# A change to a kernel

A Trainium2 kernel in Tile. Each change is traced through the code before it is run; then its result is given, and at the end why.

## The inputs

From the reference program:

~~~python
D_MODEL = 1024
BATCH = 1
SEQ = 1024
DEPTH = 1
N_MEM = 256
D_MIX = D_MODEL
ML_HEADS = 4
ML_DH = D_MIX // 2 // ML_HEADS
ML_W = ML_HEADS * ML_DH
ML_CHUNK = 64
CONV_W = 4
FX_HEADS = 8
FX_DH = (D_MIX - ML_W) // FX_HEADS
FX_W = FX_HEADS * FX_DH
Q_BLOCK = 128
X_HEADS = 4
X_DH = D_MODEL // X_HEADS
D_FF = 4 * D_MODEL
EPS = 1e-6
IN_SIZES = (2 * ML_W, ML_W, ML_W, ML_HEADS, ML_HEADS, FX_W, FX_W, FX_W, FX_HEADS)
IN_COLS = 4 * ML_W + 2 * ML_HEADS + 3 * FX_W + FX_HEADS
kernel_name = "hymba_mlstm_fox_hybrid"
_drawn_inputs = setup_inputs
def setup_inputs(seed: int = 0) -> dict:
    key = jax.random.key(seed)
    ks = jax.random.split(key, 24)
    f32 = jnp.float32
    def w(k, shape, fan_in):
        return jax.random.normal(k, shape, f32) * (fan_in ** -0.5)
    def gain(k, shape):
        return 1.0 + 0.1 * jax.random.normal(k, shape, f32)
    def small(k, shape):
        return 0.01 * jax.random.normal(k, shape, f32)
    return {
        "x": jax.random.normal(ks[0], (BATCH, SEQ, D_MODEL), f32),
        "mem": jax.random.normal(ks[1], (BATCH, N_MEM, D_MODEL), f32),
        "ln1": gain(ks[2], (DEPTH, D_MODEL)),
        "w_in": w(ks[3], (DEPTH, D_MODEL, IN_COLS), D_MODEL),
        "ml_conv_w": w(ks[4], (DEPTH, CONV_W, 2 * ML_W), CONV_W),
        "ml_conv_b": small(ks[5], (DEPTH, 2 * ML_W)),
        "ml_b_i": small(ks[6], (DEPTH, ML_HEADS)),
        "ml_b_f": 3.0 + 0.1 * jax.random.normal(ks[7], (DEPTH, ML_HEADS), f32),
        "ml_norm": gain(ks[8], (DEPTH, ML_W)),
        "fx_b_f": 3.0 + 0.1 * jax.random.normal(ks[9], (DEPTH, FX_HEADS), f32),
        "w_out": w(ks[10], (DEPTH, D_MIX, D_MODEL), D_MIX),
        "ln_x": gain(ks[11], (DEPTH, D_MODEL)),
        "ln_mem": gain(ks[12], (DEPTH, D_MODEL)),
        "w_xq": w(ks[13], (DEPTH, D_MODEL, D_MODEL), D_MODEL),
        "w_xkv": w(ks[14], (DEPTH, D_MODEL, 2 * D_MODEL), D_MODEL),
        "w_xo": w(ks[15], (DEPTH, D_MODEL, D_MODEL), D_MODEL),
        "ln2": gain(ks[16], (DEPTH, D_MODEL)),
        "w_ff1": w(ks[17], (DEPTH, D_MODEL, D_FF), D_MODEL),
        "w_ff2": w(ks[18], (DEPTH, D_FF, D_MODEL), D_FF),
        "ln_f": gain(ks[19], (D_MODEL,)),
    }
def setup_inputs(seed=0):
    import zlib
    import numpy as np
    out = dict(_drawn_inputs(seed))
    spreads = {}
    factors = {'ml_conv_b': 8.0,
     'ml_b_i': 64.0,
     'ml_b_f': 30.192,
     'fx_b_f': 31.696,
     'ln_x': 5.23,
     'ln_mem': 3.704}
    for name, (base, spread) in spreads.items():
        noise = np.random.default_rng([zlib.crc32(name.encode()), seed]).standard_normal(out[name].shape)
        drawn = base * np.exp(spread * noise) if base else spread * noise
        out[name] = __import__('jax').numpy.asarray(drawn.astype(out[name].dtype))
    for name, factor in factors.items():
        out[name] = (out[name] * factor).astype(out[name].dtype)
    return out
~~~

## The kernel

This version passes the check below.

~~~python
from contextlib import ExitStack
import numpy as np
import concourse.bass as bass
import concourse.tile as tile
from concourse import mybir
from concourse._compat import with_exitstack
F32 = mybir.dt.float32
F32R = mybir.dt.float32r
AF = mybir.ActivationFunctionType
ALU = mybir.AluOpType
PSUM = bass.MemoryType.PSUM
DRAM = bass.MemoryType.DRAM
P = 128
T = 1024
TH = 512
D = 1024
KT = D // P
NM = 256
MLH = 4
FXH = 8
FXD = 64
XH = 4
DFF = 4096
KX = 1
CA, CB = {0: (2, 2), 1: (1, 2), 2: (1, 4)}[KX]
EPS = 1e-6
BIG = 1e30
def log1p_poly(degree=11):
    n = 400
    t = np.cos(np.pi * (np.arange(n) + 0.5) / n)
    x = (t + 1) / 2
    c = np.polynomial.chebyshev.Chebyshev.fit(x, np.log1p(x) / x, degree - 1, domain=[0, 1])
    return [float(v) for v in c.convert(kind=np.polynomial.Polynomial).coef[::-1]]
@with_exitstack
def hybrid_layer(ctx: ExitStack, tc: tile.TileContext, a: dict, out: bass.AP):
    nc = tc.nc
    v, s, g = nc.vector, nc.scalar, nc.gpsimd
    pool = ctx.enter_context(tc.tile_pool(name="sb", bufs=1))
    psum = ctx.enter_context(tc.tile_pool(name="ps", bufs=1, space=PSUM))
    dram = ctx.enter_context(tc.tile_pool(name="dr", bufs=1, space=DRAM))
    count = [0]
    def name(tag):
        count[0] += 1
        return f"{tag}_{count[0]}"
    def sb(tag, shape, bufs, dt=F32):
        return pool.tile(shape, dt, tag=tag, name=name(tag), bufs=bufs)
    def act(dt=F32R):
        return sb("act", [P, 8, TH], 6, dt)
    BUFS = dict(a=1, b=2, c=2, d=2, e=2, f=2, p=2, y=1)
    def w4(shape=(P, 1024), dt=F32):
        t = sb("w4", [P, 1024], 9, dt)[: shape[0]]
        return t.rearrange("p (a b) -> p a b", b=shape[2]) if len(shape) == 3 else t
    def z4():
        return sb("z4", [P, T + 3], 2)
    def w2(tag, n=512, dt=F32, p=P):
        return sb("r_" + tag, [P, 512], BUFS[tag], dt)[:p, :n]
    def col(tag, n=1, bufs=3):
        return sb("c_" + tag, [P, 8], bufs)[:, :n]
    def ps_tile(tag, bufs, width=512):
        return psum.tile([P, width], F32, tag=tag, name=name(tag), bufs=bufs)
    def sc():
        return ps_tile("sc", 2, 1024)
    def tp():
        return ps_tile("tp", 2)
    def ov_():
        return ps_tile("ov", 1)
    turn = [0]
    banks = ["tp", "mm", "tp"]
    def mm():
        tag = banks[turn[0] % len(banks)]
        turn[0] += 1
        return ps_tile(tag, 1 if tag == "mm" else 2)
    def const(n, shape, dt=F32):
        return pool.tile(shape, dt, tag=n, name=n, bufs=1)
    load = nc.sync.dma_start
    ones = const("ones", [P, 1])
    g.memset(ones, 1.0)
    ident = const("ident", [P, P])
    g.memset(ident, 1.0)
    g.affine_select(out=ident, in_=ident, pattern=[[-1, P]], compare_op=ALU.is_equal, fill=0.0, base=0, channel_multiplier=1)
    BF16 = mybir.dt.bfloat16
    identb = const("identb", [P, P], BF16)
    v.tensor_copy(identb, ident)
    causal = const("causal", [P, P], BF16)
    g.memset(causal, 0.0)
    g.affine_select(out=causal, in_=causal, pattern=[[-1, P]], compare_op=ALU.is_ge, fill=-BIG, base=0, channel_multiplier=1)
    half = const("half", [P, 8])
    g.memset(half, -0.5)
    vec = const("vec", [P, a["vec"].shape[1]])
    def split(hi, lo, src, scale=None):
        if scale is None:
            s.activation(hi, src, AF.Copy)
            v.tensor_tensor(out=lo, in0=src, in1=hi.bitcast(F32), op=ALU.subtract)
        else:
            s.activation(hi, src, AF.Copy, scale=scale)
            v.scalar_tensor_tensor(out=lo, in0=src, scalar=scale, in1=hi.bitcast(F32), op0=ALU.mult, op1=ALU.subtract)
    aid = [v]
    spare = {}
    def rotate(*tags):
        spare[tags] = spare.get(tags, -1) + 1
        return w2(tags[spare[tags] % len(tags)])
    def weights(src, n=1024):
        return weight_parts(weight_load(src, n))
    def weight_load(src, n=1024):
        raw = sb("wr", [P, 1024], 2)[:, :n]
        load(raw, src)
        return raw
    def weight_parts(raw):
        n = raw.shape[1]
        hi = sb("wh", [P, 1024], 3, F32R)[:, :n]
        lo = sb("wl", [P, 1024], 3, F32R)[:, :n]
        parts = 2 if aid[0] is g else 1
        for i in range(parts):
            c = slice(i * n // parts, (i + 1) * n // parts)
            s.activation(hi[:, c], raw[:, c], AF.Copy)
        for i in range(parts):
            c = slice(i * n // parts, (i + 1) * n // parts)
            aid[0].tensor_tensor(out=lo[:, c], in0=raw[:, c], in1=hi[:, c].bitcast(F32), op=ALU.subtract)
        return hi, lo
    def mm3(ps, w, x, first, last):
        nc.tensor.matmul(ps, w[1], x[0], start=first, stop=False)
        nc.tensor.matmul(ps, w[0], x[1], start=False, stop=False)
        nc.tensor.matmul(ps, w[0], x[0], start=False, stop=last)
    def both(pair, f):
        return f(pair[0]), f(pair[1])
    def rsqrt_cols(out_, sums, scale, n):
        var = col("var", n)
        v.tensor_scalar(out=var, in0=sums, scalar1=scale, scalar2=EPS, op0=ALU.mult, op1=ALU.add)
        y = col("y", n)
        g.tensor_tensor(out=y, in0=var, in1=half[:, :n], op=ALU.pow)
        t = col("t", n)
        v.tensor_tensor(out=t, in0=y, in1=y, op=ALU.mult)
        v.tensor_tensor(out=t, in0=t, in1=var, op=ALU.mult)
        v.tensor_scalar(out=t, in0=t, scalar1=-0.5, scalar2=1.5, op0=ALU.mult, op1=ALU.add)
        v.tensor_tensor(out=out_, in0=y, in1=t, op=ALU.mult)
    def spread(ps, cols, n):
        for t in range(n):
            nc.tensor.matmul(ps[:, t * P : (t + 1) * P], cols[:, t : t + 1].broadcast_to([P, P]), ident, start=True, stop=True)
    def sum_cols(ps, src, n):
        for t in range(n):
            nc.tensor.matmul(ps[:, t : t + 1], src[:, t * P : (t + 1) * P], ones, start=True, stop=True)
    def square_sum(acc, x, first, by=s, add=v):
        sq = acc if first else w2("c")[:, : x.shape[-1]]
        if by is s:
            s.activation(sq, x, AF.Square)
        else:
            by.tensor_tensor(out=sq, in0=x, in1=x, op=ALU.mult)
        if not first:
            add.tensor_tensor(out=acc, in0=sq, in1=acc, op=ALU.add)
    def rsqrt_row(acc, r, nt, parts=1):
        ps = ov_()
        for t in range(nt):
            for e in range(parts):
                at = (e * nt + t) * P
                nc.tensor.matmul(ps[:, t : t + 1], acc[:, at : at + P], ones, start=e == 0, stop=e == parts - 1)
        rsqrt_cols(r, ps[:, :nt], 1.0 / D, nt)
        rb = ov_()
        spread(rb, r, nt)
        return rb[:, : nt * P]
    def norm_spread(x):
        acc = w2("b")
        for k in range(KT):
            square_sum(acc, x[:, k], k == 0)
        return rsqrt_row(acc, col("r", 4), 4)
    def norm_split(x, gain, hi, lo):
        rb = norm_spread(x)
        for k in range(KT):
            h = w2("f")
            v.scalar_tensor_tensor(out=h, in0=x[:, k], scalar=vec[:, gain + k : gain + k + 1], in1=rb, op0=ALU.mult, op1=ALU.mult)
            split(hi[:, k], lo[:, k], h)
    row = const("row", [P, T])
    rcol = const("rcol", [P, 8])
    def proj(w, x, tiles, kn=KT, order=None, into=None):
        wv = both(w, lambda t: t.rearrange("p (k c) -> p k c", k=kn))
        for half, n in order or [(hf, n) for n in range(tiles) for hf in range(2)]:
            ps = mm() if into is None else into
            for k in range(kn):
                mm3(ps, both(wv, lambda t: t[:, k, n * P : (n + 1) * P]), both(x[half], lambda t: t[:, k]), k == 0, k == kn - 1)
            yield n, half, ps
    VEC = {}
    at = 0
    for n_, w_ in (("ln1", 8), ("ln_x", 8), ("ln_mem", 8), ("ln2", 8), ("ln_f", 8), ("conv_w", 32), ("conv_b", 8), ("ml_norm", 4), ("b_i", 1), ("b_f", 1)):
        VEC[n_] = at
        at += w_
    load(vec, a["vec"])
    kxd = dram.tile([XH, P, 2, 2, NM], F32, name="kxd")
    vxd = dram.tile([XH, P, 2, 2, NM], F32, name="vxd")
    hmd = dram.tile([P, 2, KT, NM], F32, name="hmd")
    row_m = const("row_m", [P, NM])
    rcol_m = const("rcol_m", [P, 2])
    def mem_prepare():
        acc = w2("b")
        for i in range(KT // 2):
            raw = w2("f")
            load(raw.rearrange("p (k c) -> p k c", k=2), a["mem"][:, 2 * i : 2 * i + 2])
            square_sum(acc, raw, i == 0)
            hi = w2("p", dt=F32R)
            for e in range(2):
                c = slice(e * NM, e * NM + NM)
                gain = vec[:, VEC["ln_mem"] + 2 * i + e :][:, 0:1]
                split(hi[:, c], raw[:, c].bitcast(F32R), raw[:, c], gain)
            for p_, t in enumerate((hi.bitcast(F32), raw)):
                load(hmd[:, p_, 2 * i : 2 * i + 2], t.rearrange("p (k c) -> p k c", k=2))
        s.activation(row_m, rsqrt_row(acc, rcol_m, 2, 2), AF.Copy)
    def mem_keys(hm, n):
        w = both(weights(a["w_xk"][n]), lambda t: t.rearrange("p (k c) -> p k c", k=KT))
        ps = mm()
        for k in range(KT):
            mm3(ps[:, :NM], both(w, lambda t: t[:, k]), (hm[:, 0, k], hm[:, 1, k]), k == 0, k == KT - 1)
        lo = w2("p", NM)
        with tc.high_priority():
            v.tensor_tensor(out=lo, in0=ps[:, :NM], in1=row_m, op=ALU.mult)
        hi = w2("p", NM, F32R)
        split(hi, lo.bitcast(F32R), lo)
        load(kxd[n // 2, :, 0, n % 2], hi.bitcast(F32))
        load(kxd[n // 2, :, 1, n % 2], lo)
    def mem_values(hm, hd):
        ws = [both(weights(a["w_xv"][hd, i]), lambda t: t.rearrange("p (k c) -> p k c", k=4)) for i in range(2)]
        for t in range(2):
            ps = mm()[:, :NM]
            for k in range(KT):
                x = (hm[:, 0, k, t * P : (t + 1) * P], hm[:, 1, k, t * P : (t + 1) * P])
                mm3(ps, x, both(ws[k // 4], lambda z: z[:, k % 4]), k == 0, k == KT - 1)
            o = w2("p", dt=F32R).rearrange("p (e c) -> p e c", e=2)
            with tc.high_priority():
                split(o[:, 0], o[:, 1], ps, rcol_m[:, t : t + 1])
            load(vxd[hd, :, :, t], o.bitcast(F32))
    xa = act(F32)
    xb = [w4((P, 2, TH)) for _ in range(4)]
    xs = [[xa[:, k] for k in range(KT)], [xb[k // 2][:, k % 2] for k in range(KT)]]
    h = [(act(), act()), (act(), act())]
    mv = (act(), act())
    def mv_sink(t, c, ps):
        split(mv[0][:, t, c * 256 : c * 256 + 256], mv[1][:, t, c * 256 : c * 256 + 256], ps, rcol[:, t : t + 1])
    def load_x(hf, i):
        for k in range(4 * i, 4 * i + 4):
            load(xs[hf][k], a["x"][:, k, hf * TH : hf * TH + TH])
    raws = []
    for i in range(2):
        raws.append(weight_load(a["w_mv"][0, i]))
        load_x(0, i)
    for i in range(2):
        load_x(1, i)
    wg_raw = z4()[:, : KT * 16].rearrange("p (k c) -> p k c", k=KT)
    load(wg_raw, a["w_gate"])
    accs = []
    ws = []
    tiles = []
    def cut_x(hf, i, by):
        for k in range(4 * i, 4 * i + 4):
            split(h[hf][0][:, k], h[hf][1][:, k], xs[hf][k], vec[:, VEC["ln1"] + k :][:, 0:1])
            if by is not None:
                square_sum(accs[hf], xs[hf][k], k == 0, by)
    def first_values(hf, i):
        for t in range(4):
            for k in range(4 * i, 4 * i + 4):
                x = both(h[hf], lambda z: z[:, k, t * P : (t + 1) * P])
                mm3(tiles[hf][t], x, both(ws[i], lambda z: z[:, k % 4]), k == 0, k == KT - 1)
    def factors(hf):
        s.activation(row[:, hf * TH : hf * TH + TH], rsqrt_row(accs[hf], rcol[:, 4 * hf : 4 * hf + 4], 4), AF.Copy)
    for hf in range(2):
        wide = sc()
        tiles.append([wide[:, 0:256], wide[:, 512:768], mm()[:, 0:256], mm()[:, 0:256]])
        accs.append(w2("b"))
    for i in range(2):
        cut_x(0, i, g)
        ws.append(both(weight_parts(raws[i]), lambda t: t.rearrange("p (k c) -> p k c", k=4)))
        first_values(0, i)
    factors(0)
    for i in range(2):
        cut_x(1, i, None)
    for t in range(4):
        mv_sink(t, 0, tiles[0][t])
    for i in range(2):
        first_values(1, i)
    for k in range(KT):
        square_sum(accs[1], xs[1][k], k == 0)
    factors(1)
    for t in range(4, 8):
        mv_sink(t, 0, tiles[1][t - 4])
    GW = 12
    wg = w4((P, KT, P), F32R)
    g.memset(wg.bitcast(F32), 0.0)
    for src, dst in ((slice(0, 4), 0), (slice(4, 16), 64)):
        n_ = src.stop - src.start
        split(wg[:, :, dst : dst + n_], wg[:, :, dst + 32 : dst + 32 + n_], wg_raw[:, :, src])
    lf = w4((GW, T))
    ii = w4((GW, T))
    for hf in range(2):
        ps = mm()
        for k in range(KT):
            for p_ in (1, 0):
                nc.tensor.matmul(ps, wg[:, k], h[hf][p_][:, k], start=k == 0 and p_ == 1, stop=k == KT - 1 and p_ == 0)
        sl = slice(hf * TH, hf * TH + TH)
        for dst, q, b in ((ii, 0, "b_i"), (lf, 64, "b_f")):
            t = w2("c", p=GW)
            s.activation(t, ps[q + 32 : q + 32 + GW], AF.Copy)
            v.tensor_tensor(out=t, in0=ps[q : q + GW], in1=t, op=ALU.add)
            v.tensor_tensor(out=t, in0=t, in1=row[:GW, sl], op=ALU.mult)
            v.tensor_scalar(out=dst[:, sl], in0=t, scalar1=vec[0:GW, VEC[b] : VEC[b] + 1], scalar2=None, op0=ALU.add)
    e = w4((GW, T))
    s.activation(e, lf, AF.Abs)
    s.activation(e, e, AF.Exp, scale=-1.0)
    poly = log1p_poly()
    q = w4((GW, T))
    v.tensor_scalar(out=q, in0=e, scalar1=poly[0], scalar2=poly[1], op0=ALU.mult, op1=ALU.add)
    v.tensor_tensor(out=q, in0=q, in1=e, op=ALU.mult)
    for c in poly[2:]:
        v.scalar_tensor_tensor(out=q, in0=q, scalar=c, in1=e, op0=ALU.add, op1=ALU.mult)
    v.scalar_tensor_tensor(out=lf, in0=lf, scalar=0.0, in1=q, op0=ALU.min, op1=ALU.subtract)
    on = w4((GW, T))
    g.memset(on, 1.0)
    cum = e
    v.tensor_tensor_scan(out=cum, data0=on, data1=lf, initial=0.0, op0=ALU.mult, op1=ALU.add)
    rel = q
    v.tensor_tensor(out=rel, in0=ii, in1=cum, op=ALU.subtract)
    run = ii
    v.tensor_tensor_scan(out=run[0:MLH], data0=rel[0:MLH], data1=rel[0:MLH], initial=0.0, op0=ALU.max, op1=ALU.max)
    top = lf
    v.tensor_tensor(out=top[0:MLH], in0=cum[0:MLH], in1=run[0:MLH], op=ALU.add)
    neg = on
    v.tensor_scalar(out=neg[0:MLH], in0=run[0:MLH], scalar1=-1.0, scalar2=None, op0=ALU.mult)
    rows = dram.tile([MLH, T], F32, name="rows")
    load(rows, neg[0:MLH])
    gcol = const("gcol", [P, 8, MLH])
    emc = const("emc", [P, 8, MLH])
    for dst, src in ((gcol, rel), (emc, top)):
        tps = ov_()
        for j in range(8):
            nc.tensor.transpose(tps[:, j * MLH : (j + 1) * MLH], src[0:MLH, j * P : (j + 1) * P], ident[:MLH, :MLH])
        s.activation(dst.rearrange("p a b -> p (a b)"), tps[:, : 8 * MLH], AF.Copy if dst is gcol else AF.Exp, scale=1.0 if dst is gcol else -1.0)
    decay = dram.tile([2, 2, GW, T], F32, name="decay")
    cut = (w4(dt=F32R)[:GW], w4(dt=F32R)[:GW])
    for sign in range(2):
        split(cut[0], cut[1], cum, 1.0 - 2.0 * sign)
        for p_ in range(2):
            load(decay[sign, p_], cut[p_].bitcast(F32))
    def token_major(w_src, sink, cs=(0, 1)):
        for c in cs:
            ws = [both(weights(w_src[c, i]), lambda t: t.rearrange("p (k c) -> p k c", k=4)) for i in range(2)]
            for t in range(8):
                hf, tt = divmod(t, 4)
                ps = mm()[:, 0:256]
                for k in range(KT):
                    x = both(h[hf], lambda z: z[:, k, tt * P : (tt + 1) * P])
                    mm3(ps, x, both(ws[k // 4], lambda z: z[:, k % 4]), k == 0, k == KT - 1)
                sink(t, c, ps)
    def conv_silu(n, hi, lo):
        w = weights(a["w_in"][n])
        z = z4()
        g.memset(z[:, 0:3], 0.0)
        for _, hf, ps in proj(w, h, 1):
            v.tensor_tensor(out=z[:, 3 + hf * TH : 3 + hf * TH + TH], in0=ps, in1=row[:, hf * TH : hf * TH + TH], op=ALU.mult)
        y = z4()[:, :T]
        cw = VEC["conv_w"] + 4 * n
        v.tensor_scalar(out=y, in0=z[:, 0:T], scalar1=vec[:, cw : cw + 1], scalar2=vec[:, VEC["conv_b"] + n : VEC["conv_b"] + n + 1], op0=ALU.mult, op1=ALU.add)
        for j in range(1, 4):
            v.scalar_tensor_tensor(out=y, in0=z[:, j : j + T], scalar=vec[:, cw + j : cw + j + 1], in1=y, op0=ALU.mult, op1=ALU.add)
        t = z[:, 0:T]
        s.activation(t, y, AF.Tanh, scale=0.5)
        v.scalar_tensor_tensor(out=y, in0=t, scalar=1.0, in1=y, op0=ALU.add, op1=ALU.mult)
        split(hi, lo, y, 0.5)
    mix = dram.tile([2, 2, P, KT, TH], F32, name="mix")
    def ml_head(hd, q, k, og):
        fac = col("fac", 8)
        nums = []
        dens = col("dens", 8)
        sqs = col("sqs", 8)
        for hf in range(2):
            nmb = w2("a")
            load(nmb, rows[hd : hd + 1, hf * TH : hf * TH + TH].broadcast_to([P, TH]))
            num = ov_()
            acc = w2("b")
            last = 4 * hf + 3
            for j in range(last + 1):
                d0 = max(0, j - 4 * hf)
                c0 = min(d0 * P, 256)
                if j % 2 == 0:
                    spp = sc()
                sp = spp[:, j % 2 * 512 : j % 2 * 512 + 512]
                ks = both(k, lambda z: z[:, j * P : (j + 1) * P])
                mm3(sp[:, c0:], ks, both(q, lambda z: z[:, hf * TH + c0 : hf * TH + TH]), True, True)
                wt = acc if j == 0 else w2("c")
                s.activation(wt[:, c0:], nmb[:, c0:], AF.Exp, bias=gcol[:, j, hd : hd + 1])
                if j >= 4 * hf:
                    n_ = d0 * P + P - c0
                    g.affine_select(out=wt[:, c0 : c0 + n_], in_=wt[:, c0 : c0 + n_], pattern=[[1, n_]], compare_op=ALU.is_ge, fill=0.0, base=c0 - d0 * P, channel_multiplier=-1)
                v.scalar_tensor_tensor(out=wt[:, c0:], in0=sp[:, c0:], scalar=float(P) ** -0.5, in1=wt[:, c0:], op0=ALU.mult, op1=ALU.mult)
                wh, wl = w2("d", dt=F32R), w2("e", dt=F32R)
                split(wh[:, c0:], wl[:, c0:], wt[:, c0:])
                if j:
                    g.tensor_tensor(out=acc[:, c0:], in0=wt[:, c0:], in1=acc[:, c0:], op=ALU.add)
                mm3(num[:, c0:], both(mv, lambda z: z[:, j, hd * P : (hd + 1) * P]), (wh[:, c0:], wl[:, c0:]), j == 0, j == last)
            nsb = w2("f")
            s.activation(nsb, num, AF.Copy)
            sq = w2("c")
            s.activation(sq, num, AF.Square)
            ps = sc()
            sum_cols(ps[:, 0:4], acc, 4)
            sum_cols(ps[:, 4:8], sq, 4)
            s.activation(dens[:, 4 * hf : 4 * hf + 4], ps[:, 0:4], AF.Abs)
            v.tensor_copy(sqs[:, 4 * hf : 4 * hf + 4], ps[:, 4:8])
            nums.append(nsb)
        v.tensor_tensor(out=dens, in0=dens, in1=emc[:, :, hd], op=ALU.max)
        rd = col("rd", 8)
        v.reciprocal(rd, dens)
        v.tensor_tensor(out=sqs, in0=sqs, in1=rd, op=ALU.mult)
        v.tensor_tensor(out=sqs, in0=sqs, in1=rd, op=ALU.mult)
        rsqrt_cols(fac, sqs, 1.0 / P, 8)
        v.tensor_tensor(out=fac, in0=fac, in1=rd, op=ALU.mult)
        for hf in range(2):
            fb = sc()[:, :TH]
            spread(fb, fac[:, 4 * hf : 4 * hf + 4], 4)
            y = nums[hf]
            v.scalar_tensor_tensor(out=y, in0=y, scalar=vec[:, VEC["ml_norm"] + hd : VEC["ml_norm"] + hd + 1], in1=fb, op0=ALU.mult, op1=ALU.mult)
            v.scalar_tensor_tensor(out=y, in0=og[:, hf * TH : hf * TH + TH], scalar=1.0, in1=y, op0=ALU.add, op1=ALU.mult)
            yh, yl = w2("y", dt=F32R), y.bitcast(F32R)
            split(yh, yl, y, 0.5)
            load(mix[hf, 0, :, hd], yh.bitcast(F32))
            load(mix[hf, 1, :, hd], yl.bitcast(F32))
    fqk = dram.tile([2, 2, 4, P, T], F32, name="fqk")
    def fx_project(which, n):
        w = weights(a["w_in"][12 + 4 * which + n])
        for _, hf, ps in proj(w, h, 1):
            lo = w2("p")
            v.scalar_tensor_tensor(out=lo, in0=ps, scalar=1.0 if which else FXD ** -0.5, in1=row[:, hf * TH : hf * TH + TH], op0=ALU.mult, op1=ALU.mult)
            hi = w2("p", dt=F32R)
            split(hi, lo.bitcast(F32R), lo)
            load(fqk[which, 0, n, :, hf * TH : hf * TH + TH], hi.bitcast(F32))
            load(fqk[which, 1, n, :, hf * TH : hf * TH + TH], lo)
    fv = []
    def fv_sink(t, c, ps):
        if c == 0:
            fv.append(w4((P, FXH, P), F32R))
        o = fv[t][:, 4 * c : 4 * c + 4]
        split(o[:, :, 0:FXD], o[:, :, FXD:], ps.rearrange("p (h c) -> p h c", h=4), rcol[:, t : t + 1])
    def ml_project(hd):
        q = (w4(dt=F32R), w4(dt=F32R))
        k = (w4(dt=F32R), w4(dt=F32R))
        conv_silu(hd, *q)
        conv_silu(MLH + hd, *k)
        og = w4()
        for _, hf, ps in proj(weights(a["w_in"][8 + hd]), h, 1):
            o = og[:, hf * TH : hf * TH + TH]
            v.tensor_tensor(out=o, in0=ps, in1=row[:, hf * TH : hf * TH + TH], op=ALU.mult)
            s.activation(o, o, AF.Tanh, scale=0.5)
        return q, k, og
    token_major(a["w_mv"], mv_sink, (1,))
    mem_prepare()
    ready = ml_project(0)
    for hd in range(MLH):
        ml_head(hd, *ready)
        if hd < MLH - 1:
            ready = ml_project(hd + 1)
        fx_project(0, hd)
        fx_project(1, hd)
    token_major(a["w_fv"], fv_sink)
    stacks = []
    for _ in range(2):
        t = act().rearrange("p a b -> p (a b)").rearrange("p (i c) -> p i c", i=4)
        g.memset(t[0:FXD, 2:4].bitcast(F32), 0.0)
        g.memset(t[32:34, 2].bitcast(F32), 1.0)
        g.memset(t[0:2, 3].bitcast(F32), 1.0)
        stacks.append(t)
    def fx_load(hd):
        n, e = divmod(hd, 2)
        hs = stacks[hd % 2]
        rng = slice(e * FXD, e * FXD + FXD)
        lo_, up = slice(0, FXD), slice(FXD, P)
        for rows_, i, which, part in ((lo_, 0, 0, 0), (up, 0, 0, 1), (lo_, 1, 1, 0), (up, 1, 1, 0), (up, 2, 0, 0), (up, 3, 1, 1)):
            load(hs[rows_, i].bitcast(F32), fqk[which, part, n, rng, :])
        for at_, i, sign in ((0, 2, 0), (32, 3, 1)):
            load(hs[at_ : at_ + 2, i].bitcast(F32), decay[sign, :, MLH + hd, :])
    def fx_scores(hd, hf):
        qs, kh, qs2, kl = (stacks[hd % 2][:, i] for i in range(4))
        pt = act(F32).rearrange("p a b -> p (a b)").rearrange("p (i c) -> p i c", i=4)
        for d in range(4):
            i = 4 * hf + d
            wid = (i + 1) * P
            it = slice(i * P, (i + 1) * P)
            mx, den, rden = col("mx"), col("den"), col("rden")
            sp = sc()
            for c0 in range(0, wid, 512):
                c1 = min(c0 + 512, wid)
                c2 = max(c1, c0 + 256)
                nc.tensor.matmul(sp[:, c0:c2], qs2[:, it], kl[:, c0:c2], start=True, stop=False)
                nc.tensor.matmul(sp[:, c0:c2], qs[:, it], kh[:, c0:c2], start=False, stop=c1 < wid)
            nc.tensor.matmul(sp[:, wid - P : wid], identb, causal, start=False, stop=True)
            v.tensor_reduce(out=mx, in_=sp[:, :wid], axis=mybir.AxisListType.X, op=ALU.max, negate=True)
            s.activation(pt[:, d, :wid], sp[:, :wid], AF.Exp, bias=mx, accum_out=den)
            v.reciprocal(rden, den)
            g.tensor_scalar(out=pt[:, d, :wid], in0=pt[:, d, :wid], scalar1=rden, scalar2=1.0, op0=ALU.mult, op1=ALU.mult)
        return pt
    def fx_values(hd, hf, pt, om):
        rng = slice(hd % 2 * FXD, hd % 2 * FXD + FXD)
        last = 4 * hf + 3
        ov = ov_()
        for j in range(last + 1):
            d0 = max(0, j - 4 * hf)
            c0 = min(d0 * P, 256)
            ps = tp()
            for d in range(d0, 4):
                nc.tensor.transpose(ps[:, d * P : (d + 1) * P], pt[:, d, j * P : (j + 1) * P], ident)
            ph, pl = w2("d", dt=F32R), w2("e", dt=F32R)
            if d0 == 3:
                g.memset(ph[:, 256:384].bitcast(F32), 0.0)
                g.memset(pl[:, 256:384].bitcast(F32), 0.0)
            split(ph[:, d0 * P :], pl[:, d0 * P :], ps[:, d0 * P :])
            vt = fv[j][:, hd]
            nc.tensor.matmul(ov[:, c0:], vt, pl[:, c0:], start=j == 0, stop=False)
            nc.tensor.matmul(ov[:, c0:], vt, ph[:, c0:], start=False, stop=j == last)
        t = w2("c")
        s.activation(t[0:FXD], ov[FXD:], AF.Copy)
        v.tensor_tensor(out=om[hf][rng], in0=ov[0:FXD], in1=t[0:FXD], op=ALU.add)
    x1d = dram.tile([2, P, KT, TH], F32, name="x1d")
    def mix_load(k0, k1, hf):
        t = act().rearrange("p (e k) c -> p e k c", e=2)
        for p_ in range(2):
            load(t[:, p_, : k1 - k0].bitcast(F32), mix[hf, p_, :, k0:k1])
        return [(t[:, 0, k], t[:, 1, k]) for k in range(k1 - k0)]
    def mix_tile(k, hf):
        t = z4()[:, :T].bitcast(F32R).rearrange("p (e c) -> p e c", e=2)
        for p_ in range(2):
            load(t[:, p_].bitcast(F32), mix[hf, p_, :, k])
        return t[:, 0], t[:, 1]
    def out_proj(w_src, src, hf, sink):
        kn = len(src)
        per = w_src.shape[2] // (kn * P)
        for n in range(KT):
            if n % per == 0:
                w = both(weights(w_src[n // per], kn * per * P), lambda t: t.rearrange("p (k c) -> p k c", k=kn))
            at_ = n % per * P
            ps = mm()
            for k in range(kn):
                mm3(ps, both(w, lambda t: t[:, k, at_ : at_ + P]), src[k], k == 0, k == kn - 1)
            sink(n, hf, ps)
    def half_sink(n, hf, ps):
        t = rotate("p", "a")
        load(t, a["x"][:, n, hf * TH : hf * TH + TH])
        with tc.high_priority():
            v.tensor_tensor(out=t, in0=ps, in1=t, op=ALU.add)
        load(x1d[hf, :, n], t)
    hm = act().rearrange("p a b -> p (a b)").rearrange("p (e k c) -> p e k c", e=2, k=KT)
    load(hm.bitcast(F32), hmd)
    mix_ml = [mix_load(0, MLH, 0)]
    banks[:] = ["mm"]
    fx_load(0)
    fx_load(1)
    MIXB = (6, 0)
    groups = [(hd, hf) for hd in range(FXH) for hf in range(2)]
    pts = {groups[0]: fx_scores(*groups[0])}
    for at, (hd, hf) in enumerate(groups):
        if at + 1 < len(groups):
            pts[groups[at + 1]] = fx_scores(*groups[at + 1])
        if hf and hd + 2 < FXH:
            fx_load(hd + 2)
        if (hd, hf) == MIXB:
            mix_ml.append(mix_load(0, MLH, 1))
        if hd % 2 == 0 and hf == 0:
            om = [w2("f"), w2("f")]
        fx_values(hd, hf, pts.pop((hd, hf)), om)
        if hd % 2:
            hi, lo = w2("y", dt=F32R), om[hf].bitcast(F32R)
            split(hi, lo, om[hf])
            load(mix[hf, 0, :, MLH + hd // 2], hi.bitcast(F32))
            load(mix[hf, 1, :, MLH + hd // 2], lo.bitcast(F32))
    aid[0] = g
    for n in range(8):
        mem_keys(hm, n)
    for n in range(XH):
        mem_values(hm, n)
    for hf in range(2):
        more = [mix_tile(k, hf) for k in range(MLH, MLH + KX)]
        out_proj(a["w_out_a"], mix_ml[hf] + more, hf, half_sink)
    aid[0] = v
    banks[:] = ["mm", "tp", "tp"]
    mix_fx = [mix_load(MLH + KX, KT, hf) for hf in range(2)]
    h2 = []
    for hf in range(2):
        hi, lo = act(), act()
        acc = w2("b")
        def full_sink(n, hf, ps):
            t = rotate("p", "d", "e")
            load(t, x1d[hf, :, n])
            v.tensor_tensor(out=t, in0=ps, in1=t, op=ALU.add)
            load(x1d[hf, :, n], t)
            split(hi[:, n], lo[:, n], t, vec[:, VEC["ln_x"] + n :][:, 0:1])
            square_sum(acc, t, n == 0, add=g)
        out_proj(a["w_out_b"], mix_fx[hf], hf, full_sink)
        s.activation(row[:, hf * TH : hf * TH + TH], rsqrt_row(acc, col("r", 4), 4), AF.Copy)
        h2.append((hi, lo))
    def cross_head(hd, hf, oh, ol):
        kx, vx = w4(dt=F32R), w4(dt=F32R)
        load(kx.bitcast(F32), kxd[hd].rearrange("p e k c -> p (e k c)"))
        load(vx.bitcast(F32), vxd[hd].rearrange("p e m c -> p (e m c)"))
        kx, vx = (t.rearrange("p (e k c) -> p e k c", e=2, k=2) for t in (kx, vx))
        vx_parts = (vx[:, 0], vx[:, 1])
        q = []
        qp = sc()
        for kk in range(2):
            t = w4(dt=F32R).rearrange("p (e c) -> p e c", e=2)
            for _, _, ps in proj(weights(a["w_xq"][2 * hd + kk]), h2, 1, order=[(hf, 0)], into=qp[:, kk * TH : kk * TH + TH]):
                qf = w2("f")
                v.scalar_tensor_tensor(out=qf, in0=ps, scalar=1.0 / 16.0, in1=row[:, hf * TH : hf * TH + TH], op0=ALU.mult, op1=ALU.mult)
                split(t[:, 0], t[:, 1], qf)
            q.append((t[:, 0], t[:, 1]))
        pts = [(w2("d", dt=F32R), w2("e", dt=F32R)) for _ in range(2)]
        pr = z4()[:, :T].rearrange("p (i c) -> p i c", i=4)
        den, rden, mxc = col("den", 4), col("rden", 4), col("mx", 4)
        sp = sc().rearrange("p (i c) -> p i c", i=4)
        for i in range(4):
            for kk in range(2):
                mm3(sp[:, i], both(q[kk], lambda z: z[:, i * P : (i + 1) * P]), (kx[:, 0, kk], kx[:, 1, kk]), kk == 0, kk == 1)
        v.tensor_reduce(out=mxc, in_=sp, axis=mybir.AxisListType.X, op=ALU.max, negate=True)
        for i in range(4):
            s.activation(pr[:, i], sp[:, i], AF.Exp, bias=mxc[:, i : i + 1], accum_out=den[:, i : i + 1])
        v.reciprocal(rden, den)
        for i in range(4):
            g.tensor_scalar(out=pr[:, i], in0=pr[:, i], scalar1=rden[:, i : i + 1], scalar2=1.0, op0=ALU.mult, op1=ALU.mult)
        for m in range(2):
            ps = tp()
            for i in range(4):
                nc.tensor.transpose(ps[:, i * P : (i + 1) * P], pr[:, i, m * P : (m + 1) * P], ident)
            split(*pts[m], ps)
        for kk in range(2):
            n = 2 * hd + kk
            ov = ov_()
            for m in range(2):
                mm3(ov, both(vx_parts, lambda z: z[:, m, kk * P : (kk + 1) * P]), pts[m], m == 0, m == 1)
            split(oh[:, n], ol[:, n], ov)
    os_ = []
    for hf in range(2):
        oh, ol = act(), act()
        for hd in range(XH):
            cross_head(hd, hf, oh, ol)
        os_.append((oh, ol))
    x2, h3 = [], []
    banks[:] = ["mm", "tp", "tp"]
    for hf in range(2):
        y = act(F32)
        for n in range(KT):
            for _, _, ps in proj(weights(a["w_xo"][n]), os_, 1, order=[(hf, 0)]):
                t = rotate("p", "y", "a")
                load(t, x1d[hf, :, n])
                v.tensor_tensor(out=y[:, n], in0=ps, in1=t, op=ALU.add)
        hi, lo = act(), act()
        norm_split(y, VEC["ln2"], hi, lo)
        h3.append((hi, lo))
        x2.append(y)
    NB = 8
    def ff_up(b):
        us = [(w4(dt=F32R), w4(dt=F32R)) for _ in range(4)]
        ws = {}
        order = [(n, hf) for n in range(4) for hf in range(2)]
        if b == 0:
            order = [(n, hf) for hf in range(2) for n in range(3)] + order[6:]
        for n, hf in order:
            if n not in ws:
                ws[n] = weights(a["w_ff1"][4 * b + n])
            for _, _, ps in proj(ws[n], h3, 1, order=[(hf, 0)]):
                sl = slice(hf * TH, hf * TH + TH)
                r = w2("b")
                s.activation(r, ps, AF.Relu)
                v.tensor_tensor(out=r, in0=r, in1=r, op=ALU.mult)
                split(us[n][0][:, sl], us[n][1][:, sl], r)
        return us
    def ff_down(b, us, halves):
        order = [(n, hf) for n in range(KT) for hf in halves]
        at = None
        for n, hf in order:
            if at != n // 2:
                at = n // 2
                w = both(weights(a["w_ff2"][b, at]), lambda t: t.rearrange("p (k c) -> p k c", k=4))
            ps = mm()
            for k in range(4):
                mm3(ps, both(w, lambda t: t[:, k, (n % 2) * P : (n % 2 + 1) * P]), both(us[k], lambda t: t[:, hf * TH : hf * TH + TH]), k == 0, k == 3)
            v.tensor_tensor(out=x2[hf][:, n], in0=ps, in1=x2[hf][:, n], op=ALU.add)
    for b in range(NB - 1):
        ff_down(b, ff_up(b), (0, 1))
    us = ff_up(NB - 1)
    w = {}
    ends = []
    def finish(acc, hf, c0, wid, parts):
        rb = rsqrt_row(acc, col("r", wid // P), wid // P, parts)
        at_ = slice(hf * TH + c0, hf * TH + c0 + wid)
        s.activation(row[:, at_], rb, AF.Copy)
        for k in range(0, KT, 2):
            y = x2[hf][:, k : k + 2, c0 : c0 + wid]
            by, rb_ = (v, rb) if k < (6 if c0 else 4 if hf else 0) else (g, row[:, at_])
            by.tensor_tensor(out=y, in0=y, in1=rb_.rearrange("p (o c) -> p o c", o=1).broadcast_to([P, 2, wid]), op=ALU.mult)
            load(out[:, k : k + 2, hf * TH + c0 : hf * TH + c0 + wid], y)
    for hf, c0, c1, order in ((0, 0, TH, range(KT)), (1, 0, 256, range(KT)), (1, 256, TH, (6, 7, 4, 5, 2, 3, 0, 1))):
        wid = c1 - c0
        parts = 1 if wid == TH else 2
        acc = w2("b")
        for n in order:
            if n // 2 not in w:
                w[n // 2] = both(weights(a["w_ff2"][NB - 1, n // 2]), lambda t: t.rearrange("p (k c) -> p k c", k=4))
            ps = mm()[:, :wid]
            for k in range(4):
                mm3(ps, both(w[n // 2], lambda t: t[:, k, (n % 2) * P : (n % 2 + 1) * P]), both(us[k], lambda t: t[:, hf * TH + c0 : hf * TH + c1]), k == 0, k == 3)
            y = x2[hf][:, n, c0:c1]
            v.tensor_tensor(out=y, in0=ps, in1=y, op=ALU.add)
            if n == order[-1] and parts == 2:
                s.activation(acc[:, wid:], y, AF.Square)
            else:
                square_sum(acc[:, :wid], y, n == order[0])
            s.activation(y, y, AF.Copy, scale=vec[:, VEC["ln_f"] + n :][:, 0:1])
            if hf == 0 or c0 == 0 and n < 2:
                if n % 2:
                    del w[n // 2]
            if ends and n == order[1]:
                finish(*ends.pop())
        ends.append((acc, hf, c0, wid, parts))
    finish(*ends.pop())
def _layout(i):
    f = lambda n: np.asarray(i[n])
    fm = lambda x: np.ascontiguousarray(x.T.reshape(8, 128, -1).transpose(1, 0, 2))
    vc = lambda x: x.reshape(-1, 128).T
    w_in = f("w_in")[0]
    o = np.cumsum([0, 1024, 512, 512, 4, 4, 512, 512, 512, 8])
    part = lambda n: w_in[:, o[n] : o[n + 1]]
    stat = lambda w, c=128: np.ascontiguousarray(w.reshape(w.shape[0] // 128, 128, w.shape[1] // c, c).transpose(2, 1, 0, 3)).reshape(w.shape[1] // c, 128, -1)
    mov = lambda w: np.ascontiguousarray(w.reshape(2, 4, 128, -1, 256).transpose(3, 0, 2, 1, 4)).reshape(-1, 2, 128, 1024)
    pad = lambda x: np.pad(x, (0, 128 - x.size))[:, None]
    vec = np.concatenate(
        [vc(f(n).reshape(-1)) for n in ("ln1", "ln_x", "ln_mem", "ln2", "ln_f")]
        + [f("ml_conv_w")[0].reshape(4, 8, 128).transpose(2, 1, 0).reshape(128, 32)]
        + [vc(f("ml_conv_b")[0]), vc(f("ml_norm")[0]), pad(f("ml_b_i")[0]), pad(np.concatenate([f("ml_b_f")[0], f("fx_b_f")[0]]))],
        axis=1,
    )
    xkv = f("w_xkv")[0]
    return {
        "x": fm(f("x")[0]),
        "mem": fm(f("mem")[0]),
        "vec": np.ascontiguousarray(vec),
        "w_gate": np.ascontiguousarray(np.concatenate([part(3), part(4), part(8)], axis=1).reshape(8, 128, 16).transpose(1, 0, 2)),
        "w_in": np.concatenate([stat(part(n)) for n in (0, 2, 5, 6)]),
        "w_mv": mov(part(1)),
        "w_fv": mov(part(7)),
        "w_out_a": stat(f("w_out")[0][: 128 * (MLH + KX)], 128 * CA),
        "w_out_b": stat(f("w_out")[0][128 * (MLH + KX) :], 128 * CB),
        "w_xq": stat(f("w_xq")[0]),
        "w_xk": stat(np.ascontiguousarray(xkv[:, :1024])),
        "w_xv": mov(xkv[:, 1024:]),
        "w_xo": stat(f("w_xo")[0]),
        "w_ff1": stat(f("w_ff1")[0]),
        "w_ff2": np.stack([stat(f("w_ff2")[0][512 * b : 512 * b + 512], 256) for b in range(8)]),
    }
def kernel(**inputs):
    import concourse.bacc as _bacc
    from concourse.bass_utils import run_bass_kernel_spmd as _run
    arrays = _layout(inputs)
    nc = _bacc.Bacc("TRN2", target_bir_lowering=False, num_devices=1)
    aps = {n: nc.dram_tensor(n, x.shape, mybir.dt.from_np(x.dtype), kind="ExternalInput").ap() for n, x in arrays.items()}
    out = nc.dram_tensor("out", [P, KT, T], F32, kind="ExternalOutput").ap()
    with tile.TileContext(nc, schedule_with_timeline_sim=True) as tc:
        hybrid_layer(tc, aps, out)
    r = _run(nc, [arrays], core_ids=[0])
    y = r.results[0]["out"]
    return np.ascontiguousarray(y.transpose(2, 1, 0)).reshape(1, T, D)
~~~

## The check

Each version is built for the chip and then run in the instruction-level simulator with its race detector on. The run must end, and the outputs must be finite and agree with the reference within bounds. A version can fail by a data race, a semaphore race, a deadlock, NaN or inf, wrong values, a read of memory that it has not written, or a refusal by the build. The simulator fills memory that was never written with NaN and refuses most reads of bytes that still belong to an earlier tile. Tile gives a tile its slot at its first write; tiles of one tag take their slots in the order in which the code first writes them, while other ready work may be reordered; a deadlock over slots is found when the kernel is built. The race detector takes semaphore waits and drains, with what follows from them, as order. Queue order serves between TensorE's matmuls and transposes, except in the row-tile case below; on another engine it does not order a compute instruction's write after an earlier compute instruction's read, whatever the distance. It also counts as data races, when nothing orders them, two engines on one PSUM bank and 32-partition quadrant, reads included; two matmuls from different row tiles of one tiling mode into one bank and quadrant; and two Pool instructions in which different Q7 cores both read or both write the same 16 partitions, the cores being counted from each operand's start partition. A wait on an engine's compute instruction covers its earlier compute instructions. Most reads of SBUF or PSUM bytes last written under another tensor's name are refused, padding included.

## Change 1, to the kernel above

~~~diff
--- before.py
+++ after.py
@@ -664,19 +664,109 @@
                 v.tensor_tensor(out=r, in0=r, in1=r, op=ALU.mult)
                 split(us[n][0][:, sl], us[n][1][:, sl], r)
         return us
-    def ff_down(b, us, halves):
-        order = [(n, hf) for n in range(KT) for hf in halves]
-        at = None
+    def pair(*tags):
+        if len(tags) == 1:
+            t = w4(dt=F32R).rearrange("p (k c) -> p k c", k=2)
+            return [t[:, 0], t[:, 1]]
+        return [w2(t, dt=F32R) for t in tags]
+    def ff_up7(b):
+        l11, l21, l22, lt1, lt2, lt3, lt4, h11, h21 = (pair("w") for _ in range(9))
+        ht1, ht2, ht3, ht4, h22 = pair("d", "d"), pair("e", "e"), pair("f", "f"), pair("p", "p"), pair("a", "y")
+        def sub(out_, x, y):
+            v.tensor_tensor(out=out_, in0=x, in1=y.bitcast(F32), op=ALU.subtract)
+        left_, right_ = {}, {}
+        ws = {}
+        order = [(n, hf) for n in range(4) for hf in range(2)]
+        if b == 0:
+            order = [(n, hf) for hf in range(2) for n in range(3)] + order[6:]
         for n, hf in order:
-            if at != n // 2:
-                at = n // 2
-                w = both(weights(a["w_ff2"][b, at]), lambda t: t.rearrange("p (k c) -> p k c", k=4))
-            ps = mm()
-            for k in range(4):
-                mm3(ps, both(w, lambda t: t[:, k, (n % 2) * P : (n % 2 + 1) * P]), both(us[k], lambda t: t[:, hf * TH : hf * TH + TH]), k == 0, k == 3)
-            v.tensor_tensor(out=x2[hf][:, n], in0=ps, in1=x2[hf][:, n], op=ALU.add)
+            if n not in ws:
+                ws[n] = weights(a["w_ff1"][4 * b + n])
+            for _, _, ps in proj(ws[n], h3, 1, order=[(hf, 0)]):
+                i, k = divmod(n, 2)
+                r = z4()[:, :TH] if b == 0 and (i, hf) == (1, 0) else w2("b" if (i, hf) == (0, 1) else "c")
+                s.activation(r, ps, AF.Relu)
+                v.tensor_tensor(out=r, in0=r, in1=r, op=ALU.mult)
+                if (i, hf) == (0, 0):
+                    left_[k] = r
+                    split(h11[k], l11[k], r)
+                elif (i, hf) == (0, 1):
+                    right_[k] = r
+                    t = w2("c")
+                    sub(t, r, left_[k])
+                    split(ht1[k], lt1[k], t)
+                elif (i, hf) == (1, 0):
+                    split(h21[k], l21[k], r)
+                else:
+                    t = w2("c")
+                    sub(t, r, ht1[k])
+                    sub(t, t, lt1[k])
+                    split(ht2[k], lt2[k], t)
+                    split(h22[k], l22[k], r)
+                    sub(right_[k], r, right_[k])
+                    split(ht3[k], lt3[k], right_[k])
+                    sub(t, t, h21[k])
+                    sub(t, t, l21[k])
+                    split(ht4[k], lt4[k], t)
+        f = lambda hi, lo: [(hi[k], lo[k]) for k in range(2)]
+        return {1: f(h11, l11), 2: f(h21, l21), 3: f(h22, l22), 4: f(ht4, lt4), 5: f(ht1, lt1), 6: f(ht2, lt2), 7: f(ht3, lt3)}
+    def left(src):
+        q = weight_load(src).rearrange("p (q c) -> p q c", q=4)
+        q21, q11, q12, q22 = (q[:, i] for i in range(4))
+        sums = sb("wr", [P, 1024], 2).rearrange("p (q c) -> p q c", q=4)
+        s1, s2, s3, s4 = (sums[:, i] for i in range(4))
+        for o, x, y, op in ((s1, q21, q22, ALU.add), (s2, s1, q11, ALU.subtract), (s3, q11, q21, ALU.subtract), (s4, q12, s2, ALU.subtract)):
+            g.tensor_tensor(out=o, in0=x, in1=y, op=op)
+        hq = sb("z4", [P, T + 3], 2, F32R)[:, :768].rearrange("p (q c) -> p q c", q=3)
+        lq = sb("wl", [P, 1024], 3, F32R)[:, :768].rearrange("p (q c) -> p q c", q=3)
+        split(hq, lq, q[:, 1:])
+        hs, ls = (sb(t, [P, 1024], 3, F32R).rearrange("p (q c) -> p q c", q=4) for t in ("wh", "wl"))
+        split(hs, ls, sums)
+        f = lambda hi, lo, i: both((hi, lo), lambda t: t[:, i].rearrange("p (k c) -> p k c", k=2))
+        return {1: f(hq, lq, 0), 2: f(hq, lq, 1), 3: f(hs, ls, 3), 4: f(hq, lq, 2), 5: f(hs, ls, 0), 6: f(hs, ls, 1), 7: f(hs, ls, 2)}
+    def ff_down7(b, rights):
+        ahead = [left(a["w_ff2q"][b, 0])]
+        for m in range(4):
+            lefts = ahead.pop()
+            if m < 3:
+                ahead.append(left(a["w_ff2q"][b, m + 1]))
+            pa = sc()
+            pa, pc = pa[:, :TH], pa[:, TH:]
+            pb, pd = ov_(), ps_tile("mm", 1)
+            def product(ps, i, start):
+                for k in range(2):
+                    mm3(ps, both(lefts[i], lambda t: t[:, k]), rights[i][k], start and k == 0, k == 1)
+            def add(out_, x, by=v, op=ALU.add):
+                by.tensor_tensor(out=out_, in0=out_, in1=x, op=op)
+            x11, x12, x21, x22 = (x2[j][:, 2 * m + i] for i in range(2) for j in range(2))
+            product(pa, 1, True)
+            p1 = w2("b")
+            s.activation(p1, pa, AF.Copy)
+            product(pc, 5, True)
+            add(x22, pc)
+            product(pa, 2, False)
+            add(x11, pa)
+            if m:
+                product(pd, 4, True)
+                add(x21, pd, v, ALU.subtract)
+            product(pb, 6, True)
+            u2 = w2("c")
+            v.tensor_tensor(out=u2, in0=pb, in1=p1, op=ALU.add)
+            product(pc, 3, False)
+            add(x12, pc)
+            add(x12, u2, g)
+            product(pb, 7, False)
+            u3 = w2("c")
+            v.tensor_tensor(out=u3, in0=pb, in1=p1, op=ALU.add)
+            if not m:
+                product(pd, 4, True)
+                add(x21, pd, v, ALU.subtract)
+            add(x21, u3, g)
+            add(x22, u3, g)
+    banks[:] = ["tp"]
     for b in range(NB - 1):
-        ff_down(b, ff_up(b), (0, 1))
+        ff_down7(b, ff_up7(b))
+    banks[:] = ["mm", "tp", "tp"]
     us = ff_up(NB - 1)
     w = {}
     ends = []
@@ -695,7 +785,7 @@
         acc = w2("b")
         for n in order:
             if n // 2 not in w:
-                w[n // 2] = both(weights(a["w_ff2"][NB - 1, n // 2]), lambda t: t.rearrange("p (k c) -> p k c", k=4))
+                w[n // 2] = both(weights(a["w_ff2"][n // 2]), lambda t: t.rearrange("p (k c) -> p k c", k=4))
             ps = mm()[:, :wid]
             for k in range(4):
                 mm3(ps, both(w[n // 2], lambda t: t[:, k, (n % 2) * P : (n % 2 + 1) * P]), both(us[k], lambda t: t[:, hf * TH + c0 : hf * TH + c1]), k == 0, k == 3)
@@ -722,6 +812,7 @@
     part = lambda n: w_in[:, o[n] : o[n + 1]]
     stat = lambda w, c=128: np.ascontiguousarray(w.reshape(w.shape[0] // 128, 128, w.shape[1] // c, c).transpose(2, 1, 0, 3)).reshape(w.shape[1] // c, 128, -1)
     mov = lambda w: np.ascontiguousarray(w.reshape(2, 4, 128, -1, 256).transpose(3, 0, 2, 1, 4)).reshape(-1, 2, 128, 1024)
+    quarters = lambda w: np.ascontiguousarray(w.reshape(2, 2, 128, -1, 2, 128)[[0, 0, 1, 1], :, :, :, [1, 0, 0, 1]].transpose(3, 2, 0, 1, 4)).reshape(-1, 128, 1024)
     pad = lambda x: np.pad(x, (0, 128 - x.size))[:, None]
     vec = np.concatenate(
         [vc(f(n).reshape(-1)) for n in ("ln1", "ln_x", "ln_mem", "ln2", "ln_f")]
@@ -745,7 +836,8 @@
         "w_xv": mov(xkv[:, 1024:]),
         "w_xo": stat(f("w_xo")[0]),
         "w_ff1": stat(f("w_ff1")[0]),
-        "w_ff2": np.stack([stat(f("w_ff2")[0][512 * b : 512 * b + 512], 256) for b in range(8)]),
+        "w_ff2q": np.stack([quarters(f("w_ff2")[0][512 * b : 512 * b + 512]) for b in range(7)]),
+        "w_ff2": stat(f("w_ff2")[0][512 * 7 :], 256),
     }
 def kernel(**inputs):
     import concourse.bacc as _bacc
~~~

### Trace

1. The diff, hunk by hunk.
- Hunk 1a removes `ff_down`, which holds no hand-written wait. It adds `pair` (F32R tiles of tag `w4`, or of `r_d`, `r_e`, `r_f`, `r_p`, `r_a`, `r_y`) and `ff_up7`, which forms seven right operands using `r_b`, `r_c` and `z4`.
- Hunk 1b adds `left` (tags `wr`, `z4`, `wl`, `wh`, four GpSimd sums) and `ff_down7` (PSUM tags `sc`, `ov`, `mm`; `r_b`, `r_c`; updates of `x2`). `banks` is `["tp"]` during b = 0..6 and is restored afterwards.
- Hunk 2 indexes `w_ff2` by `n // 2` alone.
- Hunk 3 adds `quarters`.
- Hunk 4 makes `w_ff2q` for blocks 0..6 and `w_ff2` for block 7.

2. Layout. `w.reshape(2, 2, 128, -1, 2, 128)` of a 512 × 1024 block has axes (j, k, p, m, i, c), with m = 4. The two index lists are separated by slices, so the result is (q, k, p, m, c), and the transpose gives (m, p, q, k, c), rows of 4·2·128 = 1024. The pairs (j, i) are (0,1), (0,0), (1,0), (1,1). With A_ij for output half i and contraction half j these are A21, A11, A12, A22, the order of `q21, q11, q12, q22`. `stat(..., 256)` of the last 512 rows has shape (4, 128, 1024), and `n // 2` runs 0..3, inside it.

3. Algebra. Left: s1 = A21+A22, s2 = s1−A11, s3 = A11−A21, s4 = A12−s2. `q[:, 1:]` is A11, A12, A22, so keys 1, 2, 4 take these, and keys 3, 5, 6, 7 take s4, s1, s2, s3. Right, with B indexed by (i, hf): T1 = B12−B11, T2 = B22−T1, T3 = B22−B12, T4 = T2−B21. The updates are x11 += P1+P2, x12 += (P5+P3) + (P1+P6), x21 += −P4 + (P1+P6+P7), x22 += P5 + (P1+P6+P7). These are the Winograd identities. `x2[j][:, 2 * m + i]` with i outer gives x12 = `x2[1][:, 2m]` and x21 = `x2[0][:, 2m+1]`, as the formulas require.

4. Accumulation after a read. `product(pa, 1, True)`, a ScalarE copy, then `product(pc, 5, True)`, then `product(pa, 2, False)`. Does the start on `pc` clear the bits of `pa`? `sc` is 1024 fp32 wide, so `pa` is columns 0..511, one bank, and `pc` is columns 512..1023, the next. The Trainium skill, "PSUM — Partial Sum Buffer", states that a first matmul clears bits only in the bank holding its output, that the last-matmul flag changes nothing, and that a synchronised read of a partial sum is allowed. P2 therefore adds onto P1. The same holds for `pc` and `pb`. Banks: `sc` 4, `tp` 2, `ov` 1, `mm` 1, eight in all, with no new tag.

5. Engines. `add(x12, u2, g)`, `add(x21, u3, g)`, `add(x22, u3, g)` and the sums in `left` have SBUF operands only, all starting at partition 0, so each Q7 core keeps its own 16 partitions. Every add that reads PSUM is on VectorE with one PSUM input. No tag grows: the new tiles repeat existing shapes and `bufs`, with 4-byte elements.

6. Long-lived slots. `ff_up7` takes nine `w4` tiles against `bufs` 9, two each of d, e, f, p against 2, one of a and one of y against 1. All fit exactly. The next block's tiles wait for the last products of `ff_down7(b)`, which need none of these tags again.

7. Tags `r_c` and `r_b` (`c=2`, `b=2`) for b ≥ 1, order (0,0), (0,1), (1,0), (1,1), (2,0), (2,1), (3,0), (3,1) in (n, hf).
- (0,0): `r` is c tile 1, kept as `left_[0]`.
- (0,1): `r` is a b tile; `t` is c tile 2; `sub(t, r, left_[k])` is the last read of c tile 1; the split frees c tile 2.
- (1,0), (1,1): the same with k = 1 and the second b slot.
- (2,0): one c tile, freed by its split. (2,1): `r` and `t`, two c tiles live. (3,0) and (3,1) repeat this.
At most two c tiles are live, so blocks 1..6 are sound here.

8. The same for b = 0, where `order = [(n, hf) for hf in range(2) for n in range(3)] + order[6:]` gives (0,0), (1,0), (2,0), (0,1), (1,1), (2,1), (3,0), (3,1).
- (0,0): `divmod(0, 2)` = (0, 0); `r = w2("c")`, c tile 1, `left_[0]`.
- (1,0): i = 0, k = 1; (i, hf) = (0, 0), so again `w2("c")`, c tile 2, `left_[1]`.
- (2,0): i = 1, k = 0; the `z4()` exception applies and no c tile is taken.
- (0,1): `r = w2("b")`, then `t = w2("c")`, c tile 3, first written by `sub(t, r, left_[k])` with k = 0.
- (1,1): `t` is c tile 4, first written by the subtraction that reads `left_[1]`.
Is a c slot free for tile 3? Tile 1 is released only after all its readers, and one is the very subtraction that writes tile 3 and needs the slot to run. Tile 2 is released only after the subtraction of trip (1,1), which needs a slot for tile 4. Both slots are held by tiles whose release depends on getting a third.

9. Can reordering escape it? Running trip (0,1) before trip (1,0) would write tile 3 before tile 2, but tiles of one tag are first written in code order: 1, 2, 3, 4. The exception tests `(i, hf) == (1, 0)`, which moves trips (2,0) and (3,0) to `z4`; it does not cover `left_[1]` or `t`. `w2("c")` passes `BUFS["c"]` = 2 and the diff does not change it. The cycle stands on every schedule, in the first block of the new loop.

10. Remaining places. In b = 0 of `ff_up7`, `ws[0..2]` hold three `wh` and three `wl` slots; `ws[3]` is first needed after trip (0,1) has freed `ws[0]`. In `left`, `q` and `sums` take both `wr` slots and are freed by the two splits, which need `z4`, `wl` and `wh`. With the look-ahead, `wl` sees lq(0), ls(0), lq(1), ls(1): the fourth waits for a slot, and lq(0) is last read by product 4 of m = 0. That product depends only on `lefts` of m = 0, the rights and `pd`, so this is a delay and not a cycle. `z4` holds hq(m) and hq(m+1), two of two. `u2` and `u3` take two c slots, each freed by GpSimd adds. Every operand is written whole before its read: `hq` and `lq` over 768 columns, `h*[k]` and `l*[k]` for k = 0, 1.

11. Weighing. Layout, algebra, PSUM bits, engine operands and space hold. Rounding in the sums and differences of step 3 could only show in a run. The fault of steps 8 and 9 is certain: at b = 0, trip (0,1), a third `r_c` tile is needed while `left_[0]` and `left_[1]` hold both slots. A deadlock over slots is found when the kernel is built, before any simulation. The forecast is a deadlock.

Verdict before the run: it deadlocks (chance of passing: 3 in 100).

### Result

The version deadlocked.

~~~text
DeadlockException: Deadlock detected!
Tile r_c_1805_9242 (needed by I-9243, InstTensorTensor from kernel.py::676) is waiting for a slot of tag 'r_c' of pool 'sb' (bufs=2); all of that tag's slots are held by r_c_1792_9137, r_c_1797_9173.
Tile r_b_1835_9437 (needed by I-9438, InstActivation from kernel.py::744) is waiting for a slot of tag 'r_b' of pool 'sb' (bufs=2); all of that tag's slots are held by r_b_1804_9239, r_b_1807_9271.
Tile wl_1831_9425 (needed by I-9427, InstTensorTensor from kernel.py::93) is waiting for a slot of tag 'wl' of pool 'sb' (bufs=3); all of that tag's slots are held by wl_1823_9406, wl_1825_9410, wl_1829_9421.
Tile wr_1839_9488 (needed by I-9489, InstTensorTensor from kernel.py::719) is waiting for a slot of tag 'wr' of pool 'sb' (bufs=2); all of that tag's slots are held by wr_1827_9415, wr_1838_9486.
Tile z4_1840_9493 (needed by I-9495, InstActivation from kernel.py::92) is waiting for a slot of tag 'z4' of pool 'sb' (bufs=2); all of that tag's slots are held by z4_1822_9405, z4_1828_9420.
If the tiles on a line above must be live at the same time, raise bufs= for their tag or give some of them another tag.
  line 849, in kernel: with tile.TileContext(nc, schedule_with_timeline_sim=True) as tc:
~~~

## Trying a fix

Steps 8 and 9 found it. `r_c_1805_9242` is `t` of trip (0,1); holders `r_c_1792_9137` and `r_c_1797_9173` are `left_[0]` and `left_[1]`. The `r_b`, `wl`, `wr` and `z4` lines queue behind it. The `z4` exception should cover (0, 0), not (1, 0).

~~~diff
--- before.py
+++ after.py
@@ -685,5 +685,5 @@
             for _, _, ps in proj(ws[n], h3, 1, order=[(hf, 0)]):
                 i, k = divmod(n, 2)
-                r = z4()[:, :TH] if b == 0 and (i, hf) == (1, 0) else w2("b" if (i, hf) == (0, 1) else "c")
+                r = z4()[:, :TH] if b == 0 and (i, hf) == (0, 0) else w2("b" if (i, hf) == (0, 1) else "c")
                 s.activation(r, ps, AF.Relu)
                 v.tensor_tensor(out=r, in0=r, in1=r, op=ALU.mult)
~~~

At b = 0 `left_[0]` and `left_[1]` now fill the two `z4` slots until trips (0,1) and (1,1), while at most two `r_c` tiles are live, in (2,1) and (3,1). The first `hq` comes later in code and only waits for them. No tag grows. Trips (2,0) and (3,0) take short-lived `r_c` tiles. What remains is the rounding of the seven-product scheme, which the deadlock hid. Chance of passing: 88 in 100.

The patched version stopped with an error in the simulator.

~~~text
RuntimeError: I-9446: start=False matmul into sc_1832_9428 outside an open accumulation group in that PSUM bank (none started, already stopped, or the data belongs to another group): missing start=True?
~~~

### A second try, on top of the first

The first fault is gone: the build ended, and a second fault that it hid shows in simulation. `sc_1832_9428` is the first `sc` tile of `ff_down7`, whose left half is `pa`. `product` passes `k == 1` as stop, so `product(pa, 1, True)` closes the group. `product(pa, 2, False)` then issues matmuls with start false into that closed group, which the simulator refuses at I-9446. Step 4 argued from the chip's bits alone. The same slip stands at `product(pc, 3, False)` and `product(pb, 7, False)`. Each product must open its own group, and the sums must be made outside PSUM: `p1` into `x11`, P5 into `x12` too, and `u3` from `u2`, which holds P1+P6. Delaying stop would also keep the groups open, but `pa`, `pc` and `pb` would then be read inside one.

~~~diff
--- before.py
+++ after.py
@@ -745,6 +745,8 @@
             product(pc, 5, True)
             add(x22, pc)
-            product(pa, 2, False)
+            add(x12, pc)
+            product(pa, 2, True)
             add(x11, pa)
+            add(x11, p1, g)
             if m:
                 product(pd, 4, True)
@@ -753,10 +755,10 @@
             u2 = w2("c")
             v.tensor_tensor(out=u2, in0=pb, in1=p1, op=ALU.add)
-            product(pc, 3, False)
+            product(pc, 3, True)
             add(x12, pc)
             add(x12, u2, g)
-            product(pb, 7, False)
+            product(pb, 7, True)
             u3 = w2("c")
-            v.tensor_tensor(out=u3, in0=pb, in1=p1, op=ALU.add)
+            v.tensor_tensor(out=u3, in0=pb, in1=u2, op=ALU.add)
             if not m:
                 product(pd, 4, True)
~~~

All seven products now start and stop a group of their own, and every result is read before its bank is started again. The totals stay x11: P1+P2, x12: P5+P3+P1+P6, x22: P5+P1+P6+P7. `u2` lives until `u3` is written, so two `r_c` tiles are live against two slots, with no third needed. GpSimd reads only SBUF. The open risk is rounding, or a further refusal that has not yet shown. Chance of passing: 87 in 100.

The patched version passed the check.

The run confirms that the two patches together pass. The first alone ended the deadlock but did not pass; the second was not run alone, and the patched version was not run on a chip. The last patch removes what the simulator refused. By the rule that step 4 cites, a stop leaves the chip's bits set, so the refusal is the simulator's and does not show a wrong sum on a chip. The patch gives up the three accumulations after a read and adds two additions per `m`: `add(x12, pc)` on VectorE, which reads PSUM, and `add(x11, p1, g)` on GpSimd, which reads only SBUF. All seven products stay. "Each product must open its own group" is too strong: the run shows that this is enough, not that it is needed. The first forecast's "What remains is the rounding" was false: closed groups remained too.

## Why change 1 failed

A slot frees only after all readers of its tile have run, and tiles of one tag are first written in code order; the second rule is in the check's text, and the first is how Tile releases a slot. In the passing kernel, `ff_up` has the same trip order, but each `r` is consumed by its own `split` and is not kept for a later trip.

The second fault has its rule in the simulator's message: issued as `mm3` issues it, a matmul with start false needs an open accumulation group in its bank. The kernel before the change kept this rule, since `ff_down` gave each `mm3` chain one start and one final stop before its result was read.

On a chip. The build stops while the instructions are being ordered, so no program exists and nothing reaches a chip.

The trace in hindsight. Steps 8 and 9 decided the build failure, and both hold. Step 10's wait of the fourth `wl` tile appears in the message as a result of the `r_c` cycle.

The trace named no second fault. Step 4 reasoned from what the chip does with its bits, where the last-matmul flag changes nothing, and did not ask whether the simulator accepts a start-false matmul after the group's stop. It does not. The pass bears out the layout of step 2 and the algebra of step 3, whose totals the patched version keeps, within the check's bounds. It does not test step 4's accumulation after a read, which the patched version no longer uses.

To carry over. When a change keeps a loop's temporary tile for a later trip, count the live tiles of its tag against `bufs` under every trip order, including a special order for the first block. Include the output of the instruction that last reads the kept tile if it has the same tag, since that output needs its slot before the kept one is released. When a matmul issued as `mm3` issues it adds onto an earlier product, check also that the earlier group has not been stopped, since the simulator refuses the addition even where the chip's bits would allow it.
